# Encoder layer with modulated norm, attention, pooling, gated merge, output projection

A Trainium2 kernel in Tile, and a series of changes to it. Each change is traced through the code, then its result is given.

The kernel normalises and transposes the rows of x, modulates them with columns computed from `c` and `w_ada`, and multiplies them by the weights with a Strassen scheme of seven products per block. Each fp32 operand is split by ScalarE and VectorE into a `hi` and a `lo` part, and TensorE adds three products per pair in PSUM banks. Operand tiles live in the 56 slots of `big`, weights pass through `wp`, and partial results go to DRAM tiles. Between the product steps, entries of the `side` deque do other work such as loads, modulation and weight sums. Tile orders reads and writes of each tile with semaphores and gives a slot to a new tile once the earlier one has been released.

## The inputs

The reference program's inputs, by name, type and shape:

~~~text
x: float32 [1, 1024, 2048]
c: float32 [1, 2048]
rel_bias_table: float32 [32, 8]
w_ada: float32 [1, 2048, 6144]
b_ada: float32 [1, 6144]
pre_norm_g: float32 [1, 2048]
post_norm_g: float32 [1, 2048]
w_in: float32 [1, 2048, 4608]
attn_sink: float32 [1, 8]
w_pool_group: float32 [1, 4, 256, 256]
pool_scale: float32 [1, 1024]
w_branch_attn: float32 [1, 1024, 2048]
w_branch_pool: float32 [1, 1024, 2048]
w_merge: float32 [1, 2048, 4096]
b_merge: float32 [1, 4096]
w_out: float32 [1, 2048, 2048]
~~~

## The kernel

This version passes the check below. Parts that the changes do not touch are left out, as marked.

~~~python
import math
from collections import deque
from contextlib import ExitStack
import numpy as np
import concourse.bass as bass
import concourse.tile as tile
from concourse import mybir
from concourse.masks import make_identity
from concourse._compat import with_exitstack
F32 = mybir.dt.float32
F32R = mybir.dt.float32r
AF = mybir.ActivationFunctionType
ALU = mybir.AluOpType
AX = mybir.AxisListType
PSUM = bass.MemoryType.PSUM
DRAM = bass.MemoryType.DRAM
P = 128
S = 1024
D = 2048
KT = D // P
NH = 8
NKV = 2
GQA = NH // NKV
SPAN = 384
LINE = 512
NB = S // P
EPS = 1e-6
NEG = -1e30
POOLS = (2, 4, 8, 16)
COL_Q, COL_K, COL_V, COL_GA, COL_U, COL_GP = 0, 1024, 1280, 1536, 2560, 3584
HALF = KT // 2
SEEDED = ("z0", "z1")
MOVING = ("B11", "T3", "T2", "B21", "T4", "T1", "B22")
@with_exitstack
def encoder_layer(ctx: ExitStack, tc: tile.TileContext, x, c, table, w_ada, b_ada, pre_g,
# ... lines 36 to 42 left out
    def pool(name, bufs=1, **kw):
        return tc.tile_pool(name=name, bufs=bufs, reuse_waits="tile", **kw)
    const = ctx.enter_context(pool("const"))
    big = ctx.enter_context(pool("big", 56))
    wp = ctx.enter_context(pool("wpool"))
    dram = ctx.enter_context(tc.tile_pool(name="dram", bufs=1, space=DRAM))
    psum = ctx.enter_context(tc.tile_pool(name="psum", bufs=4, space=PSUM))
    cnt, pairs_, last_mm, last_lo = [0], [0], [None], [None]
    def uid(s):
        cnt[0] += 1
        return f"{s}_{cnt[0]}"
    def bank(tag, name="b"):
        return psum.tile([P, 512], F32, tag=tag, name=uid(name), bufs=1 if tag in SEEDED else 2)
    def slot(name, dt=F32R, shape=(P, 512)):
        return big.tile(list(shape), dt, tag="big", name=uid(name))
    def f32(ap):
        return ap.bitcast(F32)
    def split(hi, lo, src):
        nc.scalar.activation(hi, src, AF.Copy)
        return nc.vector.tensor_tensor(lo, src, f32(hi), ALU.subtract)
    def placed(f):
        with ExitStack() as order:
            for ins in (last_mm[0], last_lo[0]):
                order.enter_context(tc.issue_after(ins.ins))
            f()
    def add(o, a, b, eng=None):
        (eng or nc.vector).tensor_tensor(o, a, b, ALU.add)
    def sub(o, a, b, eng=None):
        (eng or nc.vector).tensor_tensor(o, a, b, ALU.subtract)
    load = nc.sync.dma_start
    store = nc.sync.dma_start
    side_load = side_store = nc.gpsimd.dma_start
    ident = const.tile([P, P], F32, name="ident")
    make_identity(nc, ident)
    ones = const.tile([P, 1], F32, name="ones")
    nc.vector.memset(ones, 1.0)
    eps_t = const.tile([P, 1], F32, name="eps_t")
    nc.vector.memset(eps_t, EPS)
    sink_t = const.tile([P, NH], F32, name="sink_t")
    cols = const.tile([P, 104], F32, name="cols")
    sc = const.tile([P, KT], F32, name="sc")
    modc = const.tile([P, 2, KT], F32, name="modc")
    rstd = const.tile([P, NB], F32, name="rstd")
    NIN = 4608
    KS = 4
    RAMP = 6
    bias_d = dram.tile([NH, P * LINE], F32, name="bias_d")
    line_d = dram.tile([NH, LINE], F32, name="line_d")
    part_d = dram.tile([NIN + 2 * D, S], F32, name="part_d")
    ramp_d = [dram.tile([256, S], F32, name=f"ramp_d{i}") for i in range(RAMP)]
    proj_d = dram.tile([NIN + 2 * D, S], F32, name="proj_d")
    ya_d = dram.tile([NH * P, S], F32, name="ya_d")
    yp_d = dram.tile([NH * P, S], F32, name="yp_d")
    mp_d = dram.tile([D, S], F32, name="mp_d")
    po_d = dram.tile([S, D], F32, name="po_d")
    m_d = dram.tile([D, S], F32, name="m_d")
    pg_d = dram.tile([1, D], F32, name="pg_d")
    ws_d = [dram.tile([KS * P, 4 * 512], F32, name=f"ws_d{q}") for q in range(4)]
    mt_d = {n: dram.tile([KS * P, 512], F32, name=f"mt_{n}") for n in ("T1", "T2", "T3", "T4")}
    def put(op, name, j, src):
        hi, lo = op[name][j] or (slot(f"{name}h"), slot(f"{name}l"))
        split(hi, lo, src)
        op[name][j] = (hi, lo)
    def new_op(n=4):
        return {m: [None] * n for m in MOVING}
    def pre_op(j, h1, h2, tmp):
        sub(h1[j][1], h1[j][1], h1[j][0])
        t2 = tmp()
        sub(t2, h2[j][1], h1[j][1])
        return t2
# ... lines 113 to 127 left out
    def ktile(kh, j):
        return 2 * j + kh
    def load_raws(w, n0, row0, js):
# ... lines 131 to 133 left out
        if nj == 2:
            r = wp.tile([P, 2, 2, 256], F32, tag="raw", name=uid("raw"), bufs=4)
            halves = [r[:, 0], r[:, 1]]
        else:
            halves = [wp.tile([P, 4, 256], F32, tag="raw", name=uid("raw"), bufs=4) for _ in range(2)]
# ... lines 139 to 141 left out
    def load_parts(ev, part):
        parts = {}
        for blk in ("22", "21", "11", "12"):
            parts[blk] = ev.tile([P, 512], F32, tag="ev", name=uid("part"))
            load(parts[blk], part(blk))
        return parts
    def strassen(w, n0, row0, js, op, finish, part=None, raws=None, swap=False):
# ... lines 149 to 152 left out
        def prep(src):
            hi = wp.tile([P, nj, P], F32R, tag="whi", name=uid("whi"), bufs=4)
            lo = wp.tile([P, nj, P], F32R, tag="wlo", name=uid("wlo"), bufs=4)
            last_lo[0] = split(hi, lo, src)
            return hi, lo
        def product(wts, mov, ps, fresh=False):
            hi, lo = wts
            for n, (w_, m_) in enumerate(((hi, 0), (hi, 1), (lo, 0))):
                for i, j in enumerate(js):
                    last_mm[0] = nc.tensor.matmul(ps, w_[:, i], op[mov][j][m_],
                                                  start=fresh and i == 0 and n == 0,
                                                  stop=i == nj - 1 and n == 2, skip_group_check=True)
        def new(name):
            return evs[0].tile([P, 512], F32, tag="ev", name=uid(name))
        def read(name, blk, ps):
            t = new(name)
            if part is None or name == "u2":
                nc.scalar.activation(t, ps, AF.Copy)
                ps = t
            if part is not None:
                add(t, ps, parts[blk])
            return t
        def result(blk, ps):
            if part is None:
                finish(blk, ps, None, new("c"))
            else:
                finish(blk, ps, parts[blk], parts[blk])
# ... lines 180 to 184 left out
        s3 = wp.tile([P, nj, P], F32, tag="ws", name=uid("ws"))
# ... lines 186 to 198 left out
        def t4():
            product(prep(a22), "T4", bv)
            finish("21", bv, u2, u2)
        def t1():
            product(prep(a21), "T1", bz)
            u4 = new("u4")
            nc.scalar.activation(u4, bz, AF.Copy)
            add(p7, p7, u4)
            finish("22", None, None, p7)
# ... lines 208 to 213 left out
    def block(d, n0):
        def at(blk):
            r0 = n0 + (P if blk[0] == "2" else 0)
            s0 = 512 if blk[1] == "2" else 0
            return d[r0:r0 + P, s0:s0 + 512]
        return at
    def to_dram(dst):
        def finish(blk, ps, addend, res):
            if ps is not None and addend is None:
                nc.scalar.activation(res, ps, AF.Copy)
            elif ps is not None:
                add(res, ps, addend)
            store(dst(blk), res)
        return finish
    late, evs, fetched, wanted_w = [], [None], deque(), deque()
    def fetch_weights():
        if wanted_w:
            fetched.append(load_raws(*wanted_w.popleft(), range(4)))
    def flush():
        if late:
            next(late.pop())
    def run(gen, side=None, every=(0, 2, 4, 6), at=None, then=None, ahead=True):
        for i in range(7):
            if i == 2:
# ... lines 238 to 249 left out
    def weight_of(n0):
        return (w_in, n0) if n0 < NIN else (w_merge, n0 - NIN)
# ... lines 252 to 259 left out
    rows = ev.tile([P, 512], F32, tag="ev", name="rows")[0:104, 0:P]
    for r0, src in ((0, c[0]), (16, b_ada[0, 0:D]), (32, b_ada[0, D:2 * D]),
                    (48, pre_g[0]), (64, b_merge[0]), (96, pool_scale[0])):
        n = src.shape[0] // P
        nc.scalar.dma_start(rows[r0:r0 + n, :], src.rearrange("(r p) -> r p", p=P))
    nc.scalar.dma_start(sink_t, sink[0:1, :].to_broadcast([P, NH]))
    nsink_t = const.tile([P, NH], F32, name="nsink_t")
    nc.vector.tensor_scalar(nsink_t, sink_t, -1.0, None, op0=ALU.mult)
    pr = bank("at")
    nc.tensor.transpose(pr[:, 0:104], rows, ident[0:104, 0:104])
    nc.vector.tensor_copy(cols, pr[:, 0:104])
    nc.scalar.activation(sc, cols[:, 0:16], AF.Silu)
    scz = xa2.tile([P, KT, 32], F32, name="scz")
    nc.vector.memset(scz, 0.0)
    nc.vector.tensor_copy(scz[:, :, 0], sc)
    XT = [rp.tile([P, HALF, 512], F32, name=f"XT{s}") for s in range(2)]
    xts = {}
    def fetch_rows_of_x(s):
        for si in range(4 * s, 4 * s + 4):
            for q in range(4):
                xts[si, q] = slot("xt", F32)
                load(xts[si, q], x[si * P:(si + 1) * P, q * 512:(q + 1) * 512])
    junk = [bank("at", "junk") for _ in range(2)]
    def norm_rows(si):
        ssq = ep.tile([P, 8], F32, tag="ssq", name=f"ssq{si}", bufs=4)
        for q in range(4):
            xt = xts[si, q]
            if q % 2 == 0:
                nc.scalar.activation(junk[0], xt, AF.Square, accum_out=ssq[:, q:q + 1])
            else:
                nc.vector.scalar_tensor_tensor(junk[1], xt, 1.0, xt, op0=ALU.mult, op1=ALU.mult,
                                               accum_out=ssq[:, q:q + 1])
        nc.vector.tensor_reduce(ssq[:, 4:5], ssq[:, 0:4], op=ALU.add, axis=AX.X)
        nc.scalar.activation(ssq[:, 5:6], ssq[:, 4:5], AF.Sqrt, bias=eps_t, scale=1.0 / D)
        nc.vector.reciprocal(rstd[:, si:si + 1], ssq[:, 5:6])
        for q in range(2):
            xt = xts[si, q]
            if q == 0:
                nc.vector.tensor_scalar(xt, xt, rstd[:, si:si + 1], None, op0=ALU.mult)
            else:
                nc.scalar.activation(xt, xt, AF.Copy, scale=rstd[:, si:si + 1])
            pt = bank(("mm", SEEDED[si % 2])[q], "XT1")
            for j in range(4):
                nc.tensor.transpose(pt[:, j * P:(j + 1) * P], xt[:, j * P:(j + 1) * P], ident)
            dst = XT[si // 4][:, 4 * q:4 * q + 4, (si % 4) * P:(si % 4 + 1) * P]
            src = pt.rearrange("p (k t) -> p k t", k=4)
            if q == 0:
                nc.vector.tensor_copy(dst, src)
            else:
                nc.scalar.activation(dst, src, AF.Copy)
    def ada_cols(kc, m, g, n=512):
        return w_ada[kc * P:(kc + 1) * P, g * D + m * n:g * D + (m + 1) * n]
    def mod_columns(m, acc, n=512):
        nk = n // P
        pm = bank("at", "PM")
        for g in range(2):
            for k in range(nk):
                nc.tensor.matmul(pm[:, nk * g + k:nk * g + k + 1], acc[:, g, k * P:(k + 1) * P], ones,
                                 start=True, stop=True)
        ks = slice(nk * m, nk * m + nk)
        add(modc[:, :, ks], pm[:, 0:2 * nk].rearrange("p (g k) -> p g k", g=2),
            cols[:, 16:48].rearrange("p (g k) -> p g k", g=2)[:, :, ks])
        nc.vector.scalar_tensor_tensor(modc[:, 1, ks], modc[:, 1, ks], 1.0,
                                       cols[:, 48 + nk * m:48 + nk * m + nk], op0=ALU.add, op1=ALU.mult)
    def new_acc():
        return xa2.tile([P, 2, 512], F32, tag="acc", name=uid("acc"))
    def ada_slots(m, queue):
        tiles = []
        for kc in range(KT):
            tiles.append(slot("ada", F32, (P, 2, 256)))
            queue(tiles[kc], w_ada[kc * P:(kc + 1) * P, 0:2 * D].rearrange("p (g n) -> p g n", g=2)
                  [:, :, m * 256:(m + 1) * 256])
        return tiles
    def modulation(m, tiles):
        pv = []
        def step(b):
            if b == 0:
                pv.extend(bank("sc", "GEMV")[:, 0:256] for _ in range(2))
            with ExitStack() as order:
                order.enter_context(tc.manual_schedule(engines={mybir.EngineType.PE}))
                for g in range(2):
                    for kc in range(4 * b, 4 * b + 4):
                        r = kc % 4 * 32
                        nc.tensor.matmul(pv[g][r:r + 32, :], scz[:, kc, :], tiles[kc][:, g], start=b == 0,
                                         stop=b == 3, tile_position=(0, r))
            if b == 3:
                acc = new_acc()[:, :, 0:256]
                nc.scalar.activation(acc[:, 0], pv[0], AF.Copy)
                nc.vector.tensor_copy(acc[:, 1], pv[1])
                mod_columns(m, acc, 256)
        return [lambda b=b: step(b) for b in range(4)]
    def modulation_steps(m):
        st_ = {}
        def step(kc):
# ... lines 354 to 359 left out
            at = xa.tile([P, 2, 512], F32, tag="xa", name=uid("ada"))
# ... lines 361 to 367 left out
    def modulate(eng, t, k):
        a, b = modc[:, 1, k:k + 1], modc[:, 0, k:k + 1]
        if eng is nc.scalar:
            eng.activation(t, t, AF.Identity, scale=a, bias=b)
        else:
            eng.tensor_scalar(t, t, a, b, op0=ALU.mult, op1=ALU.add)
    op = new_op()
    PAIRS = (NIN + 2 * D) // 256
    ORDER = ([COL_K, COL_V] + [b + i * 256 for i in range(4) for b in (COL_Q, COL_GA)]
             + [b + i * 256 for i in range(4) for b in (COL_U, COL_GP)]
             + [NIN + i * 256 for i in range(16)])
    def claim(js):
        for j in js:
            for name in MOVING:
                op[name][j] = slot(f"{name}h"), slot(f"{name}l")
                for t in op[name][j]:
                    nc.gpsimd.memset(f32(t)[:, 0:1], 0.0)
    def fill_steps(j):
        (b11, b12), (b21, b22) = [[XT[s][:, ktile(kh, j)] for s in range(2)] for kh in range(2)]
        k1, k2 = ktile(0, j), ktile(1, j)
        t2 = []
        def begin():
            modulate(nc.scalar, b11, k1)
            modulate(nc.vector, b12, k1)
            modulate(nc.vector, b22, k2)
            modulate(nc.scalar, b21, k2)
            put(op, "B11", j, b11)
        def sums():
            t2.append(rp.tile([P, 512], F32, tag="tf", name=uid("tf"), bufs=2))
            sub(b12, b12, b11)
            sub(t2[0], b22, b12)
            sub(b11, t2[0], b11)
        def fourth():
            put(op, "B21", j, b21)
            sub(b21, b21, t2[0])
        return [begin, sums, lambda: put(op, "T3", j, b11), lambda: put(op, "T2", j, t2[0]), fourth,
                lambda: put(op, "T4", j, b21), lambda: put(op, "T1", j, b12), lambda: put(op, "B22", j, b22)]
    def all_of(steps):
        for s_ in steps:
            s_()
    fetch_rows_of_x(0)
    fetch_rows_of_x(1)
    ada = [ada_slots(0, load)]
    raws = [load_raws(*weight_of(ORDER[0]), 0, (0, 1))]
    for si in range(NB):
        norm_rows(si)
    early.close()
    claim((0,))
    ada.append(ada_slots(1, load))
    claim((1,))
    raws += [load_raws(*weight_of(ORDER[i]), 0, (0, 1)) for i in (1, 2)]
    mark = const.tile([P, 1], F32, name="mark")
    come = ada[1][KT - 3][:, 0, 0:1]
    with tc.issue_after(nc.gpsimd.tensor_tensor(mark, come, come, ALU.add).ins):
        ada += [ada_slots(m, side_load) for m in (2, 3)]
    for m in range(2):
        all_of(modulation(m, ada[m]))
        if m == 1:
            for tag in SEEDED * 5:
                hi = op["B11"][0][0]
                nc.tensor.matmul(bank(tag, "OPEN"), hi[:, 0:P], hi, start=True, stop=True)
        all_of(fill_steps(m))
    claim((2, 3))
    side = deque([lambda: None] * (7 * RAMP))
    for m, g0, f0 in ((2, 10, 14), (3, 19, 27)):
        for n, f in enumerate(modulation(m, ada[m])):
            side[g0 + (m - 1) * n] = f
        for n, f in enumerate(fill_steps(m)):
            side[f0 + 2 * n] = f
    def ramp_pair(jj, i, parts, at):
        w, n0 = weight_of(ORDER[i])
        dst = block(part_d, ORDER[i]) if jj else block(ramp_d[i], 0)
        ahead = jj * RAMP + i + 3
        if ahead < 2 * RAMP:
            raws.append(load_raws(*weight_of(ORDER[ahead % RAMP]), 0, ((0, 1), (2, 3))[ahead // RAMP]))
        run(strassen(w, n0, 0, (2 * jj, 2 * jj + 1), op, to_dram(dst), parts, raws[jj * RAMP + i]),
            side, range(7), at, ahead=jj * RAMP + i == 2 * RAMP - 1)
    wanted_w.extend((*weight_of(n0), 0) for n0 in ORDER[RAMP:])
    wanted_w.extend((*weight_of(n0), HALF * P) for n0 in ORDER)
    wanted_w.extend((w, n * 256, 0) for w in (w_ba, w_bp) for n in range(8))
    parts = {}
    for i in range(RAMP):
# ... lines 450 to 460 left out
    i = RAMP
    def pass1(n, side, every=(0, 2, 4, 6), then=None):
        nonlocal i
        for m in range(n):
            w, n0 = weight_of(ORDER[i])
            run(strassen(w, n0, 0, range(4), op, to_dram(block(part_d, ORDER[i]))),
                side, every, None, then if m == n - 1 else None)
            i += 1
    gate_ctx = ExitStack()
    gp = gate_ctx.enter_context(pool("gatep"))
    gacc = gp.tile([P, D], F32, name="gacc")
    def gate_step(kc, q):
        qs = slice(q * 1024, (q + 1) * 1024)
        at = xa.tile([P, 1024], F32, tag="xa", name=uid("gada"))
        side_load(at, w_ada[kc * P:(kc + 1) * P, 2 * D + q * 1024:2 * D + (q + 1) * 1024])
        if kc == 0:
            nc.vector.tensor_scalar(gacc[:, qs], at, sc[:, 0:1], None, op0=ALU.mult)
        else:
            nc.vector.scalar_tensor_tensor(gacc[:, qs], at, sc[:, kc:kc + 1], gacc[:, qs],
                                           op0=ALU.mult, op1=ALU.add)
    tab = gp.tile([33, NH], F32, name="tab")
    def bias_lines():
        nc.gpsimd.memset(tab, 1.0)
        side_load(tab[0:32, :], table)
        oh = ev.tile([P, 512], F32, tag="ev", name="oh")[0:33, :]
        side_load(oh, onehot)
        pb = bank("sc")
        nc.tensor.matmul(pb[0:NH, :], tab, oh, start=True, stop=True)
        bl = ev.tile([P, 512], F32, tag="ev", name="bl")[0:NH, :]
        nc.scalar.activation(bl, pb[0:NH, :], AF.Copy)
        side_store(line_d, bl)
        side_store(bias_d.rearrange("h (p l) -> h p l", l=LINE),
              bass.AP(line_d.tensor, line_d.offset, [[LINE, NH], [0, P], [1, LINE]]))
    grow = gp.tile([KT, 4, P], F32, name="grow")
    gcol = gp.tile([P, KT], F32, name="gcol")
    def gate_columns():
        pg = bank("at")
        for k in range(KT):
            nc.tensor.matmul(pg[:, k:k + 1], gacc[:, k * P:(k + 1) * P], ones, start=True, stop=True)
        nc.vector.tensor_copy(gcol, pg[:, 0:KT])
    def gate_row():
        pt = bank("at")
        nc.tensor.transpose(pt[0:KT, 0:P], gcol, ident)
        add(grow[:, 2], pt[0:KT, 0:P], grow[:, 0])
        nc.vector.tensor_tensor(grow[:, 3], grow[:, 2], grow[:, 1], ALU.mult)
        side_store(pg_d.rearrange("a (r p) -> (a r) p", p=P), grow[:, 3])
    def fetch_gate_row():
        side_load(grow[:, 0], b_ada[0, 2 * D:3 * D].rearrange("(r p) -> r p", p=P))
        side_load(grow[:, 1], post_g[0].rearrange("(r p) -> r p", p=P))
    def weight_sums(n, tile_):
        q, j = n // 4, n % 4
# ... lines 512 to 516 left out
        def sums():
            (a11, a21), (a12, a22) = t
            sub(a21, a11, a21)
            sub(a22, a22, a21)
            add(a11, a11, a22)
            sub(a12, a12, a22)
            for n, s_ in enumerate((a11, a21, a12, a22)):
                side_store(ws_d[q][j * P:(j + 1) * P, n * 512:(n + 1) * 512], s_)
        return sums
    def with_sums(steps, first, stride, ns, tile_):
        got = {}
        def begin(f, n):
            got[n] = weight_sums(n, tile_)
            f()
        def end(f, n):
            f()
            got.pop(n)()
        for i_, n in enumerate(ns):
            a, b = first + i_ * stride, first + i_ * stride + 3
            steps[a] = lambda f=steps[a], n=n: begin(f, n)
            steps[b] = lambda f=steps[b], n=n: end(f, n)
        return steps
    steps = [s_ for m in (2, 3) for s_ in modulation_steps(m)]
    steps += [lambda kc=kc, q=q: gate_step(kc, q) for q in range(2) for kc in range(KT)]
    def in_ring():
        if not halves:
            t = xa.tile([P, 2, 512], F32, tag="xa", name=uid("wsum"))
            halves.extend([t[:, 0], t[:, 1]])
        return halves.popleft()
    halves = deque()
    side = deque(with_sums(steps, 14, 6, range(8), in_ring))
    side.extend((gate_columns, gate_row))
    side.insert(9, lambda: (fetch_gate_row(), bias_lines()))
    pass1(-(-len(side) // 4), side)
    assert not side
    gate_ctx.close()
# ... lines 553 to 556 left out
    mid = ExitStack()
    sp = mid.enter_context(pool("src"))
    H = [sp.tile([P, HALF, 512], F32, name=f"H{s}") for s in range(2)]
    h = {HALF + k: [H[s][:, k] for s in range(2)] for k in range(HALF)}
    def x_tile():
        return sp.tile([P, 512], F32, tag="xt2", name=uid("xt"), bufs=4)
    def sum_tile():
        return sp.tile([P, 512], F32, tag="ws2", name=uid("wsum"), bufs=4)
    def fetch_x(si, q):
        xt = x_tile()
        c0 = 1024 + q * 512
        side_load(xt, x[si * P:(si + 1) * P, c0:c0 + 512])
        nc.scalar.activation(xt, xt, AF.Copy, scale=rstd[:, si:si + 1])
        return xt
    def turn_x(si, q, xt):
        pt = bank("sc")
        for j in range(4):
            nc.tensor.transpose(pt[:, j * P:(j + 1) * P], xt[:, j * P:(j + 1) * P], ident)
        nc.scalar.activation(H[si // 4][:, 4 * q:4 * q + 4, (si % 4) * P:(si % 4 + 1) * P],
                             pt.rearrange("p (k t) -> p k t", k=4), AF.Copy)
    held = {}
    def x_step(n):
        if n < 2 * NB:
            held[n] = fetch_x(n // 2, n % 2)
        if n >= 3:
            turn_x((n - 3) // 2, (n - 3) % 2, held.pop(n - 3))
    steps = [lambda n=n: x_step(n) for n in range(2 * NB + 3)]
    steps += [lambda k=k, s=s: modulate((nc.scalar, nc.vector)[s], h[k][s], k) for k in h for s in range(2)]
    side = deque(with_sums(steps, 2, 4, range(8, 16), sum_tile))
    h1, h2 = ({j: h[HALF + ktile(kh, j)] for j in range(4)} for kh in range(2))
    t2 = {}
    def pre(j):
        t2[j] = pre_op(j, h1, h2, x_tile)
    side.extend(lambda j=j: pre(j) for j in range(4))
    def put_all(o, name, h1, h2, t2):
        for j in range(4):
            src = {"B11": h1[j][0], "T3": h1[j][0], "T2": t2[j], "B21": h2[j][0], "T4": h2[j][0],
                   "T1": h1[j][1], "B22": h2[j][1]}[name]
            put(o, name, j, src)
            if name == "B11":
                sub(h1[j][0], t2[j], h1[j][0])
            elif name == "B21":
                sub(h2[j][0], h2[j][0], t2[j])
    def refill(*h):
        o = new_op()
        part_of = lambda *names: [lambda n=n: put_all(o, n, *h) for n in names]
        return o, {4: part_of("B11")}, part_of("T3", "T2"), {0: part_of("B21"), 1: part_of("T4"),
                                                             3: part_of("T1"), 5: part_of("B22")}
    op2, ahead, before, among = refill(h1, h2, t2)
    pass1(PAIRS - i, side, (0, 1, 3, 4, 6), ahead)
    assert not side
    all_of(before)
    op = op2
    pidx = [0]
    side = deque()
    def next_pair(every=(0, 1, 3, 4, 6), then=None):
        n = ORDER[pidx[0]]
        w, n0 = weight_of(n)
        run(strassen(w, n0, HALF * P, range(4), op, to_dram(block(proj_d, n)),
                     block(part_d, n)), side, every, None, then)
        pidx[0] += 1
    next_pair(then=among)
# ... lines 619 to 621 left out
    with pool("attn") as ap:
        kv = {}
        def take_kv(kvh, what, halves=(0, 1)):
            if 0 in halves:
                kv[what] = tuple(ap.tile([P, S], F32R, tag=what + n, name=uid(what)) for n in ("hi", "lo"))
            hi, lo = kv[what]
            col = (COL_K if what == "k" else COL_V) + kvh * P
            for s in halves:
                sl = slice(s * 512, (s + 1) * 512)
                raw = ap.tile([P, 512], F32, tag="raw", name=uid("kvr"), bufs=2)
# ... lines 632 to 639 left out
        LAG_T, LAG_V = 1, 2
        UNITS = [(hp, j) for hp in range(NH // 2) for j in range(NB)]
        def fetch_q(u):
            hp, j = UNITS[u]
            for e in range(2):
                h = 2 * hp + e
                if j == 0:
                    bt[e] = ap.tile([P, SPAN], F32, tag=f"bt{e}", name=f"bt{h}")
                    load(bt[e], bass.AP(bias_d.tensor, bias_d[h].offset + 127, [[LINE - 1, P], [1, SPAN]]))
                qraw[e] = ap.tile([P, 512], F32, tag="raw", name=uid("qr"), bufs=2)
                load(qraw[e], proj_d[COL_Q + h * P:COL_Q + (h + 1) * P, j * P:j * P + 512])
        def split_q(e):
            hi = ap.tile([P, 512], F32R, tag=f"qhi{e}", name=uid("qhi"))
            lo = ap.tile([P, 512], F32R, tag=f"qlo{e}", name=uid("qlo"))
            nc.scalar.activation(hi, qraw[e], AF.Copy, scale=P ** -0.5)
            nc.vector.scalar_tensor_tensor(lo, qraw[e], P ** -0.5, f32(hi), op0=ALU.mult, op1=ALU.subtract)
            q[e] = hi, lo
        def open_gate(u):
            hp, j = UNITS[u]
            for e in range(2):
                h = 2 * hp + e
                g[e] = ap.tile([P, 512], F32, tag=f"g{e}", name=uid("g"))
                load(g[e], proj_d[COL_GA + h * P:COL_GA + (h + 1) * P, j * P:j * P + 512])
                nc.scalar.activation(g[e], g[e], AF.Silu)
        def blk(j):
            b0, b1 = max(0, j - 1), min(NB, j + 2)
            return b0, b1 - b0
        def scores(u, e):
# ... lines 668 to 676 left out
            p = ap.tile([P, SPAN], F32, tag="p", name=uid("p"), bufs=3)[:, 0:n * P]
            m = ap.tile([P, 4], F32, tag="m", name=uid("m"), bufs=4)
# ... lines 679 to 688 left out
        def turn(u, e):
            _, n = blk(UNITS[u][1])
            if e == 0:
                pv[u] = [ap.tile([P, 3, 2, P], F32R, tag=f"pp{i}", name=uid("pp")) for i in range(2)]
            p = pr.pop((u, e))
            pt = bank("at", "PT")
            for i in range(n):
                nc.tensor.transpose(pt[:, i * P:(i + 1) * P], p[:, i * P:(i + 1) * P], ident)
            split(pv[u][0][:, 0:n, e], pv[u][1][:, 0:n, e], pt[:, 0:n * P].rearrange("p (b q) -> p b q", b=n))
# ... lines 698 to 741 left out
    PAD = 8
    with pool("pool") as pp:
        pooled, sil = {}, {}
        def window(g, w, j):
            i = 2 * g + j
            u = pp.tile([P, S + 2 * PAD], F32, tag="u", name=f"u{i}")
# ... lines 748 to 752 left out
            while n < w:
                nxt = pp.tile([P, S + 2 * PAD], F32, tag="win", name=f"win{i}_{n}", bufs=2)
# ... lines 755 to 765 left out
            hi = pp.tile([P, S], F32R, tag="phi", name=f"phi{i}", bufs=2)
            lo = pp.tile([P, S], F32R, tag="plo", name=f"plo{i}", bufs=2)
# ... lines 768 to 770 left out
        def mix(g, j):
            i = 2 * g + j
            if j == 0:
                raw = pp.tile([P, 2, 256], F32, tag="wg", name=f"wg{g}")
                load(raw, w_pg[g].rearrange("(k p) n -> p k n", p=P))
                gh = pp.tile([P, 2, 256], F32R, tag="wgh", name=f"wgh{g}")
                gl = pp.tile([P, 2, 256], F32R, tag="wgl", name=f"wgl{g}")
# ... lines 778 to 780 left out
            sg = pp.tile([P, S], F32, tag="sil", name=f"sil{i}")
# ... lines 782 to 804 left out
    def y_steps(yd, store_to):
        def get(k, s):
            t = sp.tile([P, 512], F32, tag="y", name=uid("y"), bufs=16)
            load(t, yd[k * P:(k + 1) * P, s * 512:(s + 1) * 512])
            h1, h2, _ = store_to
            (h1, h2)[k % 2].setdefault(k // 2, []).append(t)
        def pre(j):
            h1, h2, t2 = store_to
            t2[j] = pre_op(j, h1, h2, lambda: sp.tile([P, 512], F32, tag="tf", name=uid("tf"), bufs=4))
        return [lambda k=k, s=s: get(k, s) for k in range(8) for s in range(2)] + \
            [lambda j=j: pre(j) for j in range(4)]
# ... lines 816 to 825 left out
    for b, w in enumerate((w_ba, w_bp)):
# ... lines 827 to 830 left out
        else:
# ... lines 832 to 837 left out
            for _ in range(2):
                t = mr.tile([P, 2, 512], F32, tag="raw2", name=uid("mt"), bufs=2)
                mt2 += [t[:, 0], t[:, 1]]
            op_m = new_op(KS)
            def merged_sums(j):
                sub(m_t[2 * j, 1], m_t[2 * j, 1], m_t[2 * j, 0])
                sub(mt2[j], m_t[2 * j + 1, 1], m_t[2 * j, 1])
        gates = {}
        def fetch_gate(i, blk, b=b):
            gt = ev.tile([P, 512], F32, tag="gt", name=uid("gt"), bufs=4)
            load(gt, block(proj_d, NIN + b * D + i * 256)(blk))
            col = 64 + b * KT + 2 * i + (1 if blk[0] == "2" else 0)
            nc.scalar.activation(gt, gt, AF.Sigmoid, bias=cols[:, col:col + 1])
            gates[i, blk] = gt
# ... lines 852 to 854 left out
        for i in range(8):
            def finish(blk, ps, addend, res, gates=gates, i=i, b=b):
# ... lines 857 to 865 left out
                else:
                    if i < KS:
                        dst = mr.tile([P, 512], F32, tag="mraw", name=uid("mr"))
                        m_t[2 * i + (blk[0] == "2"), int(blk[1]) - 1] = dst
                    else:
                        dst = ev.tile([P, 512], F32, tag="pv", name=uid("pv"), bufs=2)
# ... lines 872 to 877 left out
                if wanted:
                    fetch_gate(*wanted.popleft())
            if b == 1 and i == 7:
                side.extend([lambda: None] * 3)
                side.extend(lambda j=j: put(op_m, "B11", j, m_t[2 * j, 0]) for j in range(KS))
            run(strassen(w, i * 256, 0, range(4), op, finish), side,
                (0, 2, 4) if b == 0 else range(7))
        flush()
        assert not side
    def mslot(name, dt=F32, shape=(P, 512)):
        return mr.tile(list(shape), dt, tag="mraw", name=uid(name))
    op = op_m
    PRODUCTS = (("B11", "a11"), ("T2", "s2"), ("B21", "a12"), ("T3", "s3"), ("T1", "s1"), ("T4", "a22"),
                ("B22", "s4"))
    BLOCKS = (0, 1, 3, 2)
    ORDERS = [PRODUCTS] * 3 + [PRODUCTS[:4] + (PRODUCTS[5], PRODUCTS[4], PRODUCTS[6])]
    SUMS = ("s1", "s3", "s4", "s2")
    SETS = (("sc", "sc", "at", "at"), ("mm", "mm", *SEEDED))
    queue = deque((q, w) for n, q in enumerate(BLOCKS) for _, w in ORDERS[n])
    loaded, ready = deque(), deque()
    def load_wo():
        if not queue:
            return
        q, name = queue.popleft()
        tiles = []
        for g in range(0, KS, 2):
            r = wp.tile([P, 2, 512], F32, tag="raw", name=uid("wr"), bufs=4)
            if name[0] == "a":
                r0, n0 = (q // 2 * 8 + 2 * g) * P, (int(name[1]) - 1) * 1024 + q % 2 * 512
                load(r, w_out[r0:r0 + 4 * P, n0:n0 + 512]
                     .rearrange("(j k p) n -> k p j n", k=2, p=P)[int(name[2]) - 1])
            else:
                c0 = SUMS.index(name) * 512
                load(r, ws_d[q][g * P:(g + 2) * P, c0:c0 + 512].rearrange("(j p) n -> p j n", p=P))
            tiles += [r[:, 0], r[:, 1]]
        loaded.append(tiles)
    def prep_wo():
        if not loaded:
            return
        ws = []
        for src in loaded.popleft():
            if len(queue) + len(loaded) == 1:
                hi, lo = slot("whi"), slot("wlo")
            else:
                hi = wp.tile([P, 512], F32R, tag="whi", name=uid("whi"), bufs=4)
                lo = wp.tile([P, 512], F32R, tag="wlo", name=uid("wlo"), bufs=4)
            split(hi, lo, src)
            ws.append((hi, lo))
        ready.append(ws)
    def product(mov, banks, fresh, by_rows=False):
        ws = ready.popleft()
        load_wo()
        order = [(t, j) for t in range(4) for j in range(KS)] if by_rows else \
            [(t, j) for j in range(KS) for t in range(4)]
        for t, j in order:
            hi, lo = op[mov][j]
            wh, wl = ws[j]
            ts_ = slice(t * P, (t + 1) * P)
            for n, (m_, w_) in enumerate(((hi, wh), (hi, wl), (lo, wh))):
                nc.tensor.matmul(banks[t], m_[:, ts_], w_, start=fresh and j == 0 and n == 0,
                                 stop=j == KS - 1 and n == 2, skip_group_check=True)
        prep_wo()
    def four(tag, bufs=4):
        return [ev.tile([P, 512], F32, tag=tag, name=uid(tag), bufs=bufs) for _ in range(4)]
    def at_rows(d, blk, t, i):
        r0, n0 = (int(blk[1]) - 1) * 512 + t * P, (int(blk[0]) - 1) * (d.shape[1] // 2) + i * 512
        return d[r0:r0 + P, n0:n0 + 512]
    def out_sums(i, banks, fetch_op, keep=None):
        bx, bz = banks
        def tiles(tag):
            return four(tag) if keep is None else [mslot("po") for _ in range(4)]
        def done(name, t, r):
            if keep is None:
                store(at_rows(po_d, name, t, i), r)
            else:
                keep.setdefault(name, []).append(r)
        def copied(name, ps):
            for t in range(4):
                r = ev.tile([P, 512], F32, tag="pv", name=uid("c"), bufs=2) if keep is None else mslot("po")
                nc.scalar.activation(r, ps[t], AF.Copy)
                done(name, t, r)
        def summed(name, r, ps):
            for t in range(4):
                add(r[t], ps[t], r[t])
                done(name, t, r[t])
# ... lines 963 to 988 left out
    def put_first(n):
        if n == 0:
            for j in range(KS):
                put(op, "B21", j, m_t[2 * j + 1, 0])
                sub(m_t[2 * j + 1, 0], m_t[2 * j + 1, 0], mt2[j])
        elif n < 5:
            name, k, s = (("T3", 0, 0), ("T1", 0, 1), ("T4", 1, 0), ("B22", 1, 1))[n - 1]
            for j in range(KS):
                put(op, name, j, m_t[2 * j + k, s])
# ... lines 998 to 1011 left out
    def put_later(n):
# ... lines 1013 to 1015 left out
        for j in range(KS):
            t = ev.tile([P, 512], F32, tag=("gt", "ev")[n % 2], name=uid("lm"), bufs=4)
# ... lines 1018 to 1023 left out
    def first_fetch(n):
        put_first(n)
        if n >= 5:
            later_sums(n - 5)
    def new_banks(q):
        sets = [[bank(g, "OUT") for g in SETS[(q + k) % 2]] for k in range(2)]
        return sets
# ... lines 1031 to 1041 left out
    for n in range(2):
        pgrow.append(mr.tile([P, D // 2], F32, tag="raw2", name=uid("pgrow"), bufs=2))
        load(pgrow[n], pg_d[0:1, n * D // 2:(n + 1) * D // 2].to_broadcast([P, D // 2]))
    ssq = const.tile([P, NB, 4], F32, name="ssq")
    rows_x = {}
    def fetch_sums(blk, tile_):
        last[blk] = [tile_() for _ in range(4)]
        for t in range(4):
            side_load(last[blk][t], at_rows(po_d, blk, t, 0))
    def squares(i, blk, t, r):
        junk = ev.tile([P, 512], F32, tag="pv", name=uid("jk"), bufs=2)
        si, sl_ = (int(blk[1]) - 1) * 4 + t, 2 * i + int(blk[0]) - 1
        nc.scalar.activation(junk, r, AF.Square, accum_out=ssq[:, si, sl_:sl_ + 1])
    def weigh(i, blk, r, ps):
        nc.vector.tensor_tensor(r, ps, pgrow[int(blk[0]) - 1][:, i * 512:(i + 1) * 512], ALU.mult)
    def take(i, blk, ps, r):
        for t in range(4):
            add(r[t], ps[t], r[t])
            squares(i, blk, t, r[t])
            weigh(i, blk, r[t], r[t])
    def seeded(ps, r):
        for t in range(4):
            add(r[t], ps[t], r[t])
    def opening(banks, r12, then):
        bx, bz = banks
        product("B11", bx, True)
        for t in range(4):
            nc.scalar.activation(bz[t], bx[t], AF.Copy)
        then()
        product("T2", bz, False)
        seeded(bz, r12)
        product("B21", bx, False)
    def ev_tile(tag):
        return ev.tile([P, 512], F32, tag=tag, name=uid("po"), bufs=4)
# ... lines 1076 to 1083 left out
    take(1, "22", bx, kept["22"])
    product("T4", bz, False)
    take(1, "21", bz, kept["21"])
    product("B22", bx, False)
    take(1, "12", bx, kept["12"])
    def fetch_rows(half, t):
        si = half * 4 + t
        rows_x[si] = [slot("xr", F32) for _ in range(4)]
        for n in range(4):
            side_load(rows_x[si][n], x[si * P:(si + 1) * P, n * 512:(n + 1) * 512])
    def finish_rows(half, t):
        si = half * 4 + t
        s_ = const.tile([P, 4], F32, tag="st", name=uid("st"), bufs=2)
        nc.vector.tensor_reduce(s_[:, 0:1], ssq[:, si], op=ALU.add, axis=AX.X)
        nc.scalar.activation(s_[:, 1:2], s_[:, 0:1], AF.Sqrt, bias=eps_t, scale=1.0 / D)
        nc.vector.reciprocal(s_[:, 2:3], s_[:, 1:2])
        for n in (1, 3, 2, 0):
            o_ = (last, kept)[n % 2][f"{n // 2 + 1}{half + 1}"][t]
            nc.vector.scalar_tensor_tensor(o_, o_, s_[:, 2:3], rows_x[si][n], op0=ALU.mult, op1=ALU.add)
            store(out[si * P:(si + 1) * P, n * 512:(n + 1) * 512], o_)
    bx, bz = new_banks(3)
    def fetch_second():
        for blk in ("22", "21"):
            fetch_sums(blk, lambda: slot("po", F32))
    opening((bx, bz), last["12"], fetch_second)
    take(0, "11", bx, last["11"])
    for t in range(2):
        fetch_rows(0, t)
    product("T3", bz, False)
    for t in range(4):
        add(bx[t], bz[t], last["21"][t])
    for t in range(4):
        add(bz[t], bz[t], last["22"][t])
        sub(last["12"][t], last["12"][t], bz[t])
    for t in range(2, 4):
        fetch_rows(0, t)
    product("T4", bx, False, by_rows=True)
    for t in range(2):
        fetch_rows(1, t)
    for t in range(4):
        squares(0, "21", t, bx[t])
        weigh(0, "21", last["21"][t], bx[t])
        finish_rows(0, t)
    product("T1", bz, False, by_rows=True)
    for t in range(2, 4):
        fetch_rows(1, t)
    for t in range(4):
        squares(0, "22", t, bz[t])
        weigh(0, "22", last["22"][t], bz[t])
        add(bz[t], bz[t], last["12"][t])
    product("B22", bz, False, by_rows=True)
    for t in range(4):
        squares(0, "12", t, bz[t])
        weigh(0, "12", last["12"][t], bz[t])
        finish_rows(1, t)
_INS = ['x', 'c', 'rel_bias_table', 'w_ada', 'b_ada', 'pre_norm_g', 'post_norm_g', 'w_in',
        'attn_sink', 'w_pool_group', 'pool_scale', 'w_branch_attn', 'w_branch_pool', 'w_merge',
        'b_merge', 'w_out']
def _bucket_rows():
    rel = np.arange(LINE) - 255
    n = np.abs(rel)
    nf = np.maximum(n, 1).astype(np.float32)
    large = 8 + (np.log(nf / np.float32(8)) / np.float32(math.log(16.0)) * np.float32(8)).astype(np.int32)
    large = np.minimum(large, 15)
    bucket = np.where(rel > 0, 16, 0) + np.where(n < 8, n, large)
    rows = np.zeros((33, LINE), np.float32)
    ok = n <= 128
    rows[bucket[ok], np.arange(LINE)[ok]] = 1.0
    rows[32, ~ok] = NEG
    return rows
def kernel(**inputs):
# ... lines 1155 to 1159 left out
    for name, a in given:
        arrays[f"in_{name}_dram"] = a
        args.append(nc.dram_tensor(f"in_{name}_dram", a.shape, mybir.dt.from_np(a.dtype),
                                   kind="ExternalInput").ap())
    args.append(nc.dram_tensor("out_0_dram", (1, S, D), F32, kind="ExternalOutput").ap())
# ... lines 1165 to 1169 left out
~~~

## The check

Each version is built for the chip and then run in the instruction-level simulator with its race detector on. The run must end, and the outputs must be finite and agree with the reference within bounds. A version can fail by a data race (a PSUM bank conflict among them), a semaphore race, a deadlock, NaN or inf, wrong values, a read of memory that it has not written, or a refusal by the build. The simulator fills memory that was never written with NaN and refuses most reads of bytes that still belong to an earlier tile. Tile gives a tile its slot at its first write; tiles of one tag take their slots in the order in which the code first writes them, while other ready work may be reordered; a deadlock over slots is found when the kernel is built.

## Change 1, to the kernel above

~~~diff
--- before.py
+++ after.py
@@ -429,9 +429,9 @@
         all_of(fill_steps(m))
     claim((2, 3))
     side = deque([lambda: None] * (7 * RAMP))
-    for m, g0, f0 in ((2, 10, 14), (3, 19, 27)):
+    for m, g0, f0 in ((2, 10, 14), (3, 20, 25)):
         for n, f in enumerate(modulation(m, ada[m])):
-            side[g0 + (m - 1) * n] = f
+            side[g0 + n] = f
         for n, f in enumerate(fill_steps(m)):
             side[f0 + 2 * n] = f
     def ramp_pair(jj, i, parts, at):
~~~

The change moves the four `modulation(3, ada[3])` steps to consecutive entries of `side` from index 20, and starts `fill_steps(3)` at index 25 with its stride of two. Two things are to be checked: whether every step of `fill_steps(2)` and `fill_steps(3)` keeps an entry of `side` to itself, and whether the `modc` columns of block 3 are complete before its first fill step reads them.

`side` has 42 entries. For block 2 the loop fills 10 to 13 with modulation and 14, 16, 18, 20, 22, 24, 26, 28 with `fill_steps(2)`. For block 3, `side[g0 + n] = f` then writes 20, 21, 22 and 23. Entries 20 and 22 held `put(op, "T2", j, t2[0])` and `fourth` of block 2; both are replaced and never run.

The columns of block 3 are complete: the step at 23 calls `mod_columns` for columns 6 and 7, and `begin` reads them at 25.

`claim((2, 3))` writes only `f32(t)[:, 0:1]` of the T2 pair. Blocks 0 and 1 hold 28 of the 56 slots, and the other 28 carried `ada` tiles, so 511 columns still belong to one. In `ramp_pair` with `jj` = 1, T2's matmul reads the `hi` tile there, which would be stale weights on a chip too. B21 of block 2 is also unfilled, but is used later.

Verdict: it reads memory that it has not written, or goes out of bounds.

Result: the version read memory that it had not written, or went out of bounds.

~~~text
RuntimeError: Attempt to read data for sbuf tensor T2h_171_762 (id: 163) accessed memory that's potentially conflicting with
  - ada_123_528 (line 57, id: 131)
~~~

## Change 2, to the kernel above

~~~diff
--- before.py
+++ after.py
@@ -47,7 +47,7 @@
     wp = ctx.enter_context(pool("wpool"))
     dram = ctx.enter_context(tc.tile_pool(name="dram", bufs=1, space=DRAM))
     psum = ctx.enter_context(tc.tile_pool(name="psum", bufs=4, space=PSUM))
-    cnt, pairs_, last_mm, last_lo = [0], [0], [None], [None]
+    cnt, pairs_, last_mm, last_lo, last_hi = [0], [0], [None], [None], [None]
     def uid(s):
         cnt[0] += 1
         return f"{s}_{cnt[0]}"
@@ -58,7 +58,7 @@
     def f32(ap):
         return ap.bitcast(F32)
     def split(hi, lo, src):
-        nc.scalar.activation(hi, src, AF.Copy)
+        last_hi[0] = nc.scalar.activation(hi, src, AF.Copy)
         return nc.vector.tensor_tensor(lo, src, f32(hi), ALU.subtract)
     def placed(f):
         with ExitStack() as order:
@@ -489,7 +489,7 @@
         bl = ev.tile([P, 512], F32, tag="ev", name="bl")[0:NH, :]
         nc.scalar.activation(bl, pb[0:NH, :], AF.Copy)
         side_store(line_d, bl)
-        side_store(bias_d.rearrange("h (p l) -> h p l", l=LINE),
+        nc.scalar.dma_start(bias_d.rearrange("h (p l) -> h p l", l=LINE),
               bass.AP(line_d.tensor, line_d.offset, [[LINE, NH], [0, P], [1, LINE]]))
     grow = gp.tile([KT, 4, P], F32, name="grow")
     gcol = gp.tile([P, KT], F32, name="gcol")
@@ -574,20 +574,22 @@
             nc.tensor.transpose(pt[:, j * P:(j + 1) * P], xt[:, j * P:(j + 1) * P], ident)
         nc.scalar.activation(H[si // 4][:, 4 * q:4 * q + 4, (si % 4) * P:(si % 4 + 1) * P],
                              pt.rearrange("p (k t) -> p k t", k=4), AF.Copy)
-    held = {}
+    held, AHEAD = {}, 5
     def x_step(n):
         if n < 2 * NB:
             held[n] = fetch_x(n // 2, n % 2)
-        if n >= 3:
-            turn_x((n - 3) // 2, (n - 3) % 2, held.pop(n - 3))
-    steps = [lambda n=n: x_step(n) for n in range(2 * NB + 3)]
+        if n >= AHEAD:
+            turn_x((n - AHEAD) // 2, n % 2 ^ AHEAD % 2, held.pop(n - AHEAD))
+    steps = [lambda n=n: x_step(n) for n in range(2 * NB + AHEAD)]
     steps += [lambda k=k, s=s: modulate((nc.scalar, nc.vector)[s], h[k][s], k) for k in h for s in range(2)]
-    side = deque(with_sums(steps, 2, 4, range(8, 16), sum_tile))
     h1, h2 = ({j: h[HALF + ktile(kh, j)] for j in range(4)} for kh in range(2))
     t2 = {}
     def pre(j):
         t2[j] = pre_op(j, h1, h2, x_tile)
-    side.extend(lambda j=j: pre(j) for j in range(4))
+    steps += [lambda j=j: pre(j) for j in range(4)]
+    every = (0, 1, 3, 4, 6)
+    steps += [lambda: None] * (len(every) * (PAIRS - i) - len(steps))
+    side = deque(with_sums(steps, 2 * NB + 1, 4, range(8, 16), x_tile))
     def put_all(o, name, h1, h2, t2):
         for j in range(4):
             src = {"B11": h1[j][0], "T3": h1[j][0], "T2": t2[j], "B21": h2[j][0], "T4": h2[j][0],
@@ -603,7 +605,7 @@
         return o, {4: part_of("B11")}, part_of("T3", "T2"), {0: part_of("B21"), 1: part_of("T4"),
                                                              3: part_of("T1"), 5: part_of("B22")}
     op2, ahead, before, among = refill(h1, h2, t2)
-    pass1(PAIRS - i, side, (0, 1, 3, 4, 6), ahead)
+    pass1(PAIRS - i, side, every, ahead)
     assert not side
     all_of(before)
     op = op2
@@ -924,7 +926,7 @@
             split(hi, lo, src)
             ws.append((hi, lo))
         ready.append(ws)
-    def product(mov, banks, fresh, by_rows=False):
+    def product(mov, banks, fresh, by_rows=False, prepare=True):
         ws = ready.popleft()
         load_wo()
         order = [(t, j) for t in range(4) for j in range(KS)] if by_rows else \
@@ -936,7 +938,8 @@
             for n, (m_, w_) in enumerate(((hi, wh), (hi, wl), (lo, wh))):
                 nc.tensor.matmul(banks[t], m_[:, ts_], w_, start=fresh and j == 0 and n == 0,
                                  stop=j == KS - 1 and n == 2, skip_group_check=True)
-        prep_wo()
+        if prepare:
+            prep_wo()
     def four(tag, bufs=4):
         return [ev.tile([P, 512], F32, tag=tag, name=uid(tag), bufs=bufs) for _ in range(4)]
     def at_rows(d, blk, t, i):
@@ -1099,7 +1102,8 @@
         nc.vector.reciprocal(s_[:, 2:3], s_[:, 1:2])
         for n in (1, 3, 2, 0):
             o_ = (last, kept)[n % 2][f"{n // 2 + 1}{half + 1}"][t]
-            nc.vector.scalar_tensor_tensor(o_, o_, s_[:, 2:3], rows_x[si][n], op0=ALU.mult, op1=ALU.add)
+            last_lo[0] = nc.vector.scalar_tensor_tensor(o_, o_, s_[:, 2:3], rows_x[si][n],
+                                                        op0=ALU.mult, op1=ALU.add)
             store(out[si * P:(si + 1) * P, n * 512:(n + 1) * 512], o_)
     bx, bz = new_banks(3)
     def fetch_second():
@@ -1110,6 +1114,7 @@
     for t in range(2):
         fetch_rows(0, t)
     product("T3", bz, False)
+    prep_wo()
     for t in range(4):
         add(bx[t], bz[t], last["21"][t])
     for t in range(4):
@@ -1117,20 +1122,27 @@
         sub(last["12"][t], last["12"][t], bz[t])
     for t in range(2, 4):
         fetch_rows(0, t)
-    product("T4", bx, False, by_rows=True)
+    product("T4", bx, False, by_rows=True, prepare=False)
     for t in range(2):
         fetch_rows(1, t)
-    for t in range(4):
+    def close_rows(t):
         squares(0, "21", t, bx[t])
         weigh(0, "21", last["21"][t], bx[t])
         finish_rows(0, t)
+    for t in range(2):
+        close_rows(t)
+    with tc.issue_after(last_lo[0].ins):
+        prep_wo()
     product("T1", bz, False, by_rows=True)
     for t in range(2, 4):
         fetch_rows(1, t)
+    close_rows(2)
     for t in range(4):
         squares(0, "22", t, bz[t])
         weigh(0, "22", last["22"][t], bz[t])
         add(bz[t], bz[t], last["12"][t])
+        if t == 0:
+            close_rows(3)
     product("B22", bz, False, by_rows=True)
     for t in range(4):
         squares(0, "12", t, bz[t])
~~~

The change deepens the x prefetch to `AHEAD`, moves the second-half weight sums into the `xt2` ring, issues the `bias_d` store from `nc.scalar`, and re-times `prep_wo` and `finish_rows` at the end. Two things are to be checked: whether x tiles, weight sums and `t2` can share four `xt2` slots without a circular wait, and whether `ready` yields matching weights to "T4", "T1" and "B22".

`xt2` tiles are first written in this order: sixteen x tiles, four tiles each for sums 8 to 13, `t2[0]` to `t2[3]` (steps 37 to 40), then sums 14 and 15. x4 needs the slot of x0, given back by the transposes of `turn_x` at step 5. Those need scaled x0, `ident` and an `sc` bank, and no later `xt2` tile. Sums 8 need the transposes of x12 to x15, sums 9 to 13 the stores of the sums before, and `t2` those of sums 13. Sums 14 need the last reads of `t2` in B11, T2 and B21, which use `H` and `big`. Some releases stand later in the code, but none needs the waiting tile, so ready work passes it and no circle closes.

`queue`, `loaded` and `ready` are first-in, first-out, and the last `ORDERS` entry ends with a22, s1, s4. From "T3" on, `prep_wo` has been called two, three and four times before "T4", "T1" and "B22" pop, with one `load_wo` per product. A surplus call returns. s1 takes `big` slots; s4 reuses those of a22 after "T4".

Verdict: it passes the check.

Result: the version passed the check.

## Change 3, on top of change 2

~~~diff
--- before.py
+++ after.py
@@ -559,16 +559,15 @@
     H = [sp.tile([P, HALF, 512], F32, name=f"H{s}") for s in range(2)]
     h = {HALF + k: [H[s][:, k] for s in range(2)] for k in range(HALF)}
     def x_tile():
-        return sp.tile([P, 512], F32, tag="xt2", name=uid("xt"), bufs=4)
-    def sum_tile():
-        return sp.tile([P, 512], F32, tag="ws2", name=uid("wsum"), bufs=4)
+        return sp.tile([P, 512], F32, tag="xt2", name=uid("xt"), bufs=8)
     def fetch_x(si, q):
         xt = x_tile()
         c0 = 1024 + q * 512
-        side_load(xt, x[si * P:(si + 1) * P, c0:c0 + 512])
-        nc.scalar.activation(xt, xt, AF.Copy, scale=rstd[:, si:si + 1])
+        nc.scalar.dma_start(xt, x[si * P:(si + 1) * P, c0:c0 + 512])
         return xt
     def turn_x(si, q, xt):
+        with tc.issue_after(last_hi[0].ins):
+            nc.scalar.activation(xt, xt, AF.Copy, scale=rstd[:, si:si + 1])
         pt = bank("sc")
         for j in range(4):
             nc.tensor.transpose(pt[:, j * P:(j + 1) * P], xt[:, j * P:(j + 1) * P], ident)
~~~

The change gives `xt2` eight slots, drops `sum_tile`, loads x from `nc.scalar`, and moves the `rstd` scaling into `turn_x` behind `last_hi[0]`. Two things are to be checked: whether each `nc.scalar` load into a reused `xt2` slot waits only on work that can finish before it, and whether each `xt` is scaled exactly once after its load and before its transposes.

`x_step(n)` fetches tile n and then turns tile n − 5, so in the order of the code at most six x tiles are live in eight slots. Loads 0 to 7 take fresh slots. Load n from 8 to 15 needs the slot of x tile n − 8, whose last readers are the four transposes of `turn_x` at step n − 3, three entries earlier in the code. Those transposes wait on the scaling in the same call, which ScalarE is given before load n, and on an `sc` bank freed by its earlier reader. None waits on load n or on anything behind it, so every load on `nc.scalar` can be issued.

`fetch_x` now issues only the load. The one activation that scales these tiles, with `scale=rstd[:, si:si + 1]`, stands in `turn_x`, and `held.pop(n - AHEAD)` hands each of the sixteen tiles to it once, at n = 5 to 20. The activation reads what the load wrote and the transposes read what it wrote, so the tile's semaphores order all three. `last_hi[0]` is an earlier `split` on ScalarE that reads no `xt`; the added edge points backwards.

Verdict: it passes the check.

Result: the version passed the check.

## Change 4, on top of change 3

~~~diff
--- before.py
+++ after.py
@@ -891,7 +891,7 @@
     PRODUCTS = (("B11", "a11"), ("T2", "s2"), ("B21", "a12"), ("T3", "s3"), ("T1", "s1"), ("T4", "a22"),
                 ("B22", "s4"))
     BLOCKS = (0, 1, 3, 2)
-    ORDERS = [PRODUCTS] * 3 + [PRODUCTS[:4] + (PRODUCTS[5], PRODUCTS[4], PRODUCTS[6])]
+    ORDERS = [PRODUCTS] * 3 + [tuple(PRODUCTS[n] for n in (0, 2, 1, 3, 5, 4, 6))]
     SUMS = ("s1", "s3", "s4", "s2")
     SETS = (("sc", "sc", "at", "at"), ("mm", "mm", *SEEDED))
     queue = deque((q, w) for n, q in enumerate(BLOCKS) for _, w in ORDERS[n])
@@ -1108,7 +1108,11 @@
     def fetch_second():
         for blk in ("22", "21"):
             fetch_sums(blk, lambda: slot("po", F32))
-    opening((bx, bz), last["12"], fetch_second)
+    product("B11", bx, True)
+    for t in range(4):
+        nc.scalar.activation(bz[t], bx[t], AF.Copy)
+    fetch_second()
+    product("B21", bx, False)
     take(0, "11", bx, last["11"])
     for t in range(2):
         fetch_rows(0, t)
~~~

The change reorders the last entry of `ORDERS` and replaces the last block's `opening` call with "B11", copies into `bz`, `fetch_second` and "B21". Two things are to be checked: whether each `product` call of that block pops from `ready` the weights that belong to its operand, and whether `bz` holds every product and the `last["12"]` addend its readers need.

The last `ORDERS` entry now yields a11, a12, s2, s3, a22, s1, s4, meant for "B11", "B21", "T2", "T3", "T4", "T1", "B22". The last block makes six `product` calls: "B11", "B21", "T3", "T4", "T1", "B22". Each pops one entry from `ready`. "B11" and "B21" get a11 and a12, but "T3" gets s2, "T4" gets s3, "T1" gets a22 and "B22" gets s1; s4 is never used.

`bz` starts as a copy of the "B11" sums. In the version it starts from, `opening` also ran `product("T2", bz, False)` and `seeded(bz, r12)`, which added `bz` into `last["12"]`. Neither call remains, so `bz` lacks the T2 product and `last["12"]` holds only the fetched addend.

The "11" sums are whole. "T3" with s2 spoils `bz`, which `add(bx[t], bz[t], last["21"][t])` carries into the "21" block, columns 1024 to 1535 of rows 0 to 511, where "T4" adds its own wrong product. "22" and "12" take the same `bz`. Nothing raises an error; the output holds finite wrong numbers.

Verdict: it gives wrong values.

Result: the version gave wrong values.

~~~text
output 0 (1, 1024, 2048): relative error 4.634e-01 (under 2e-2 is asked for); farthest at (0, 242, 1038): 7.8969244956970215 for -2.183117151260376
~~~

## Change 5, on top of change 3

~~~diff
--- before.py
+++ after.py
@@ -278,7 +278,7 @@
         for si in range(4 * s, 4 * s + 4):
             for q in range(4):
                 xts[si, q] = slot("xt", F32)
-                load(xts[si, q], x[si * P:(si + 1) * P, q * 512:(q + 1) * 512])
+                (nc.scalar.dma_start if si < 2 and q % 2 else load)(xts[si, q], x[si * P:(si + 1) * P, q * 512:(q + 1) * 512])
     junk = [bank("at", "junk") for _ in range(2)]
     def norm_rows(si):
         ssq = ep.tile([P, 8], F32, tag="ssq", name=f"ssq{si}", bufs=4)
@@ -309,13 +309,14 @@
                 nc.scalar.activation(dst, src, AF.Copy)
     def ada_cols(kc, m, g, n=512):
         return w_ada[kc * P:(kc + 1) * P, g * D + m * n:g * D + (m + 1) * n]
+    last_pm = [None]
     def mod_columns(m, acc, n=512):
         nk = n // P
         pm = bank("at", "PM")
         for g in range(2):
             for k in range(nk):
-                nc.tensor.matmul(pm[:, nk * g + k:nk * g + k + 1], acc[:, g, k * P:(k + 1) * P], ones,
-                                 start=True, stop=True)
+                last_pm[0] = nc.tensor.matmul(pm[:, nk * g + k:nk * g + k + 1],
+                                              acc[:, g, k * P:(k + 1) * P], ones, start=True, stop=True)
         ks = slice(nk * m, nk * m + nk)
         add(modc[:, :, ks], pm[:, 0:2 * nk].rearrange("p (g k) -> p g k", g=2),
             cols[:, 16:48].rearrange("p (g k) -> p g k", g=2)[:, :, ks])
@@ -388,10 +389,10 @@
         t2 = []
         def begin():
             modulate(nc.scalar, b11, k1)
+            put(op, "B11", j, b11)
             modulate(nc.vector, b12, k1)
             modulate(nc.vector, b22, k2)
             modulate(nc.scalar, b21, k2)
-            put(op, "B11", j, b11)
         def sums():
             t2.append(rp.tile([P, 512], F32, tag="tf", name=uid("tf"), bufs=2))
             sub(b12, b12, b11)
~~~

The change issues some early x loads from `nc.scalar`, records the last `pm` matmul in `last_pm`, and moves the "B11" `put` directly behind the modulation of `b11`. Two things are to be checked: whether `norm_rows` reads each `xts` tile only after its load lands, whichever queue issued it, and whether the "B11" pair is split from `b11` after its modulation and before `sums` overwrites it.

`fetch_rows_of_x` writes 32 tiles of `big`. Four of them, (0, 1), (0, 3), (1, 1) and (1, 3), are now issued from `nc.scalar`. With the 16 tiles of `ada[0]` that is 48 of 56 slots, so no x load waits for a release. The Trainium skill, page "DMA: Bandwidth & Descriptors", says that queues give no order between DMAs and that only the full completion increment means the data has landed. `norm_rows` reads each tile through `xts[si, q]`, so Tile makes its Square, its VectorE sum and its scaling wait on that tile's own load, from either queue.

In `begin`, `modulate(nc.scalar, b11, k1)` writes `b11`, and `put` then reads it twice: the ScalarE copy into `hi` and the VectorE subtraction into `lo`. Both follow the modulation through the `XT` tile. The three modulations now behind them write `b12`, `b22` and `b21`, which are other slices. `b11` is next overwritten by `sub(b11, t2[0], b11)` in `sums`, a later step, and that write waits for both reads. The pair comes from modulated `b11`.

Verdict: it passes the check.

Result: the version passed the check.

## Change 6, on top of change 3

~~~diff
--- before.py
+++ after.py
@@ -278,7 +278,7 @@
         for si in range(4 * s, 4 * s + 4):
             for q in range(4):
                 xts[si, q] = slot("xt", F32)
-                load(xts[si, q], x[si * P:(si + 1) * P, q * 512:(q + 1) * 512])
+                (nc.scalar.dma_start if si < 2 and q % 2 else load)(xts[si, q], x[si * P:(si + 1) * P, q * 512:(q + 1) * 512])
     junk = [bank("at", "junk") for _ in range(2)]
     def norm_rows(si):
         ssq = ep.tile([P, 8], F32, tag="ssq", name=f"ssq{si}", bufs=4)
@@ -309,13 +309,14 @@
                 nc.scalar.activation(dst, src, AF.Copy)
     def ada_cols(kc, m, g, n=512):
         return w_ada[kc * P:(kc + 1) * P, g * D + m * n:g * D + (m + 1) * n]
+    last_pm, last_gemv = [None], [None]
     def mod_columns(m, acc, n=512):
         nk = n // P
         pm = bank("at", "PM")
         for g in range(2):
             for k in range(nk):
-                nc.tensor.matmul(pm[:, nk * g + k:nk * g + k + 1], acc[:, g, k * P:(k + 1) * P], ones,
-                                 start=True, stop=True)
+                last_pm[0] = nc.tensor.matmul(pm[:, nk * g + k:nk * g + k + 1],
+                                              acc[:, g, k * P:(k + 1) * P], ones, start=True, stop=True)
         ks = slice(nk * m, nk * m + nk)
         add(modc[:, :, ks], pm[:, 0:2 * nk].rearrange("p (g k) -> p g k", g=2),
             cols[:, 16:48].rearrange("p (g k) -> p g k", g=2)[:, :, ks])
~~~

The change issues the odd-`q` x loads of the first two row blocks from `nc.scalar`, stores each `mod_columns` matmul in `last_pm`, and declares `last_gemv`. Two things are to be checked: whether the `nc.scalar` and `nc.sync` loads fill the `big` slots in an order whose waits can all be met, and whether no code needs an instruction from `last_gemv` while it holds `None`.

The 32 x tiles are the first tiles of `big` to be written, in the order of the loops over `si` and `q`, and the 16 tiles of `ada[0]` come next. That makes 48 of 56 slots. Each x load, the four on `nc.scalar` included, therefore takes a fresh slot and carries no wait for a release. The 14 tiles of `claim((0,))` raise the count to 62, so six of them are the first to need released slots. They are written by `nc.gpsimd.memset`, and wait for x tiles that `norm_rows` has read. `norm_rows` itself waits on its loads, its banks, its constants and its earlier rows, not on a claimed tile, so every wait is met.

`last_gemv` occurs once, in its declaration, and no printed line takes `.ins` from it or passes it to `tc.issue_after`. `last_pm[0]` is assigned from each matmul and not read either. The matmul keeps output column `nk * g + k`, operands `acc` and `ones`, and both flags, so `pm` holds the same columns for the `add`.

Verdict: it passes the check.

Result: the version passed the check.
